# A change to a kernel

A Trainium2 kernel in raw Bass. Each change is traced through the code before it is run; then its result is given, and at the end why.

## The inputs

From the reference program:

~~~python
D_MODEL = 1024
BATCH = 1
SEQ = 512
DEPTH = 1
HEAD_DIM = 64
N_Q_HEADS = D_MODEL // HEAD_DIM
N_KV_HEADS = N_Q_HEADS // 4
D_CONV = D_MODEL
CONV_WIDTH = 3
WINDOW = 128
BLOCK = 128
D_FF = ((8 * D_MODEL // 3 + 127) // 128) * 128
EPS = 1e-6
SPLITS = [D_CONV, D_CONV, D_CONV,
          N_Q_HEADS * HEAD_DIM, N_KV_HEADS * HEAD_DIM, N_KV_HEADS * HEAD_DIM,
          D_MODEL, D_MODEL]
D_IN = sum(SPLITS)
kernel_name = "hybrid_gated_conv_swa_encoder_block"
_drawn_inputs = setup_inputs
def setup_inputs(seed: int = 0) -> dict:
    key = jax.random.key(seed)
    ks = jax.random.split(key, 16)
    nrm = jax.random.normal
    f32 = jnp.float32
    L, D = DEPTH, D_MODEL
    return {
        "x": nrm(ks[0], (BATCH, SEQ, D), f32),
        "c": nrm(ks[1], (BATCH, D), f32),
        "w_ada": nrm(ks[2], (L, D, 6 * D), f32) * (0.5 * D ** -0.5),
        "b_ada": nrm(ks[3], (L, 6 * D), f32) * 0.01,
        "norm1_gain": 1.0 + 0.02 * nrm(ks[4], (L, D), f32),
        "w_in": nrm(ks[5], (L, D, D_IN), f32) * D ** -0.5,
        "conv_w": nrm(ks[6], (L, CONV_WIDTH, D_CONV), f32) * CONV_WIDTH ** -0.5,
        "q_gain": 1.0 + 0.02 * nrm(ks[7], (L, HEAD_DIM), f32),
        "k_gain": 1.0 + 0.02 * nrm(ks[8], (L, HEAD_DIM), f32),
        "sink": 0.5 * nrm(ks[9], (L, N_Q_HEADS), f32),
        "w_o": nrm(ks[10], (L, D, D), f32) * D ** -0.5,
        "norm2_gain": 1.0 + 0.02 * nrm(ks[11], (L, D), f32),
        "w_up": nrm(ks[12], (L, D, 2 * D_FF), f32) * D ** -0.5,
        "ffn_conv_w": nrm(ks[13], (L, CONV_WIDTH, D_FF), f32) * CONV_WIDTH ** -0.5,
        "ffn_conv_b": 0.01 * nrm(ks[14], (L, D_FF), f32),
        "w_down": nrm(ks[15], (L, D_FF, D), f32) * D_FF ** -0.5,
    }
def setup_inputs(seed=0):
    import zlib
    import numpy as np
    out = dict(_drawn_inputs(seed))
    spreads = {}
    factors = {'b_ada': 4.606,
     'norm1_gain': 7.692,
     'q_gain': 200.0,
     'k_gain': 200.0,
     'sink': 8.0,
     'norm2_gain': 64.0,
     'ffn_conv_b': 200.0}
    for name, (base, spread) in spreads.items():
        noise = np.random.default_rng([zlib.crc32(name.encode()), seed]).standard_normal(out[name].shape)
        drawn = base * np.exp(spread * noise) if base else spread * noise
        out[name] = __import__('jax').numpy.asarray(drawn.astype(out[name].dtype))
    for name, factor in factors.items():
        out[name] = (out[name] * factor).astype(out[name].dtype)
    return out
~~~

## The kernel

This version passes the check below. Parts that the changes do not touch are left out, as marked.

~~~python
import concourse.bass as bass
from concourse import mybir
from contextlib import ExitStack
import numpy as np
class Tally:
    def __init__(self, eng, sem):
        self.eng, self.sem, self.n, self.turn = eng, sem, 0, 0
    def enter(self, i, per):
        self.start, self.per, self.turn = self.n, per, i * per
    def leave(self, turns):
        assert self.n - self.start == self.per, (self.n - self.start, self.per)
        self.n, self.turn = self.start + turns * self.per, 0
# ... lines 13 to 15 left out
    def link(self, ins):
        self.inc(ins)
        self.eng.wait_ge(self.sem, self.turn + self.n)
def encoder_block(nc, x, c, w_ada, b_ada, norm1_gain, w_in, conv_w, q_gain, k_gain, sink, w_o,
                  norm2_gain, w_up, ffn_conv_w, ffn_conv_b, w_down, out):
    fp32, f32r = mybir.dt.float32, mybir.dt.float32r
    ALU, ACT, AX = mybir.AluOpType, mybir.ActivationFunctionType, mybir.AxisListType
    MUL, ADD, SUB, MAX = ALU.mult, ALU.add, ALU.subtract, ALU.max
    P = 128
    S, D = x.shape[1], x.shape[2]
    KT = D // P
    NB = S // P
    HD = q_gain.shape[1]
    H = D // HD
    KV = H // 4
    HG = H // KV
    FF = w_down.shape[1]
    FT = FF // P
    PC = 2 * P
    EPS = 1e-6
    BAND = 3 * P
    MASKED = -1e35
    GELU_C, GELU_S = 0.044715, float(np.sqrt(2 / np.pi))
    RS = 1.0 / np.sqrt(HD)
    COL_B, COL_C, COL_U, COL_Q = 0, D, 2 * D, 3 * D
    COL_K = 4 * D
    COL_V = COL_K + KV * HD
    COL_GA = COL_V + KV * HD
# ... lines 44 to 50 left out
    CH = [8, 8, FT - 16]
    P_END = P_DOWN + len(CH) * (D // PC)
    PA_C, PA_B, PA_G1, PA_G2, PA_CW = 0, KT, 7 * KT, 8 * KT, 9 * KT
    PA_QG, PA_KG = 12 * KT, 12 * KT + 1
    ROWS1 = 12 * KT + 2
    PA_FW, PA_FB = ROWS1, ROWS1 + 3 * FT
# ... lines 57 to 62 stand in the diff
    out_v = out[0].rearrange("(b p) n -> p b n", p=P)
    ctx = ExitStack()
    with ctx:
        def sb(name, shape, dt=fp32, into=ctx):
            return into.enter_context(nc.sbuf_tensor(name, shape, dt))
        def sem(name):
            return ctx.enter_context(nc.semaphore(name))
        h_hi = sb("h_hi", [P, KT, S], f32r)
        h_lo = sb("h_lo", [P, KT, S], f32r)
        xT = sb("xT", [P, KT, S])
        w_raw = sb("w_raw", [P, 2, 8, PC])
        w_hi = sb("w_hi", [P, 2, 2, 8, P], f32r)
        w_lo = sb("w_lo", [P, 2, 2, 8, P], f32r)
        par = sb("par", [P, ROWS1 + ROWS2])
        mod = sb("mod", [P, 6 * KT])
        amp = sb("amp", [P, 2, KT])
        c_act = sb("c_act", [P, 2, KT])
        ident = sb("ident", [P, P])
        ones = sb("ones", [P, P])
        sink_b = sb("sink_b", [P, H])
        ndist = sb("ndist", [P, BAND])
        st = sb("st", [P, 8, 16])
        sm = sb("sm", [P, 7, NB, HG])
        a_buf = sb("a_buf", [P, 2, S])
        b_buf = sb("b_buf", [P, 2, S])
        y_buf = sb("y_buf", [P, 2, S])
        pad_f = sb("pad_f", [P, 2 * (S + 2)])
        pad = [pad_f[:, u * (S + 2):(u + 1) * (S + 2)] for u in range(2)]
        start = ExitStack()
        x_nat = sb("x_nat", [P, NB, D], into=start)
# ... lines 93 to 98 stand in the diff
        k_st = sb("k_st", [P, 2, KV, S], f32r, into=mixer)
        v_nat = sb("v_nat", [P, NB, KV * HD], into=mixer)
        q_st = sb("q_st", [P, HG, S], f32r, into=mixer)
        v_hi = sb("v_hi", [P, NB, 2, HD], f32r, into=mixer)
        v_lo = sb("v_lo", [P, NB, 2, HD], f32r, into=mixer)
        bias = sb("bias", [P, HG, BAND], into=mixer)
        prob = sb("prob", [P, 2, HG, BAND], into=mixer)
        pt_hi = sb("pt_hi", [P, 2, HG * P], f32r, into=mixer)
        pt_lo = sb("pt_lo", [P, 2, HG * P], f32r, into=mixer)
        ada = sb("ada", [P, 2, D], into=mixer)
        acc = sb("acc", [P, D], into=mixer)
        mixer.close()
        k_nat = prob[:, 0, :, :].rearrange("p h j -> p (h j)")[:, 0:NB * KV * HD]
        k_sq = prob[:, 1, :, :].rearrange("p h j -> p (h j)")[:, 0:NB * KV * HD]
        k_T = merged[:, 0:2, :]
        channel = ExitStack()
        g_hi = sb("g_hi", [P, FT, S], f32r, into=channel)
        g_lo = sb("g_lo", [P, FT, S], f32r, into=channel)
        channel.close()
        par_rows = w_raw[:, 1, :, :].rearrange("p k n -> p (k n)")
        bank = [ctx.enter_context(nc.psum_tensor(f"bank{i}", [P, S], fp32)) for i in range(8)]
        SC, TB, OB, MB = (2, 3), (4, 5), 6, 7
        par_in, sink_in = sem("par_in"), sem("sink_in")
        c_in = sem("c_in")
        x_in = [sem(f"x_in{b}") for b in range(NB)]
        ada0_in = [sem(f"ada0_in{k}") for k in range(RING)]
# ... lines 125 to 127 left out
        const_done = sem("const_done")
        dist_done = sem("dist_done")
        bias_done = sem("bias_done")
        hi_ready = sem("hi_ready")
        lo_ready = sem("lo_ready")
        units_done = sem("units_done")
        par_t, par_c = sem("par_transposed"), sem("par_copied")
# ... lines 135 to 140 stand in the diff
        var_ready, root_ready = sem("var_ready"), sem("root_ready")
        kn_ready, kt_done, kh_done, kl_done = sem("k_normed"), sem("k_transposed"), sem("k_high"), sem("k_low")
        g_act, g_dve = sem("drained_by_act"), sem("drained_by_dve")
        score_free, t_free, o_free, m_free = sem("score_free"), sem("t_free"), sem("o_free"), sem("m_free")
# ... lines 145 to 158 left out
        act_done, dve_done, pool_done = sem("act_steps"), sem("dve_steps"), sem("pool_steps")
# ... lines 160 to 164 left out
        block = ctx.enter_context(nc.Block())
        @block.sync
        def _(sp):
            def load(i, per, n, src):
# ... lines 169 to 184 stand in the diff
            load(None, 0, 1, wi[:, :, COL_V:COL_V + PC])
            with sp.Fori(1, KV + 1) as g1:
                g = g1 - 1
# ... lines 188 to 194 stand in the diff
                load(None, 0, P_WO + n, wo[:, :, n * PC:(n + 1) * PC])
            with sp.Fori(1, FF // PC + 1) as j1:
                j = j1 - 1
                for n in range(2):
                    load(j, 2, P_UP + n, wu[:, :, bass.ds(j1 * PC + (n * FF - PC), PC)])
            with sp.Fori(1, 3) as i1:
# ... lines 201 to 205 left out
        def _(pool):
            steps = Tally(pool, pool_done)
            def low(i, per, n):
                for u in range(2):
                    pool.wait_ge(hi_ready, at(i, 2 * per, 2 * n + u + 1))
                    pool.tensor_tensor(w_lo[:, n % 2, u], w_raw[:, n % 2, :, u * P:(u + 1) * P],
                                       w_hi[:, n % 2, u], SUB).then_inc(lo_ready, 1)
            steps.link(pool.memset(ident[:, :], 0.0))
            pool.affine_select(out=ident[:, :], in_=ident[:, :], compare_op=ALU.not_equal, fill=1.0, base=0,
                               pattern=[[-1, P]], channel_multiplier=1).then_inc(const_done, 1)
            pool.memset(ones[:, :], 1.0).then_inc(const_done, 1)
            pool.iota(ndist[:, :], pattern=[[-1, BAND]], base=P, channel_multiplier=1,
                      allow_small_or_imprecise_dtypes=True).then_inc(const_done, 1)
            pool.wait_ge(dist_done, 1)
            steps.link(pool.affine_select(out=ndist[:, :], in_=ndist[:, :], compare_op=ALU.is_ge, fill=MASKED,
                                          base=2 * P, pattern=[[-1, BAND]], channel_multiplier=1))
# ... lines 222 to 232 stand in the diff
                    if n == 5:
                        pool.wait_ge(score_free, g * (NB * HG) + (NB * HG + 2))
                    low(g, NM, P_MIX + n + 1)
                    if n == 5:
                        pool.tensor_scalar(bias[:, :, :], bias[:, :, :], 2.0 ** (-8 * HG // H), 1.0,
                                           MUL, MUL).then_inc(bias_done, 1)
            for k in range(KT - 2):
                pool.wait_ge(m_hi, k + 1)
                pool.tensor_tensor(h_lo[:, k, :], merged[:, k, :], h_hi[:, k, :], SUB).then_inc(m_lo, 1)
            for n in range(P_WO + 1, P_UP + 2):
                low(None, 0, n)
            with pool.Fori(0, FF // PC) as j:
                for n in range(2):
                    low(j, 2, P_UP + n + 2)
            for n in range(P_DOWN + 2, P_END):
                low(None, 0, n)
        @block.scalar
        def _(act):
            steps = Tally(act, act_done)
            def high(i, per, n, units=(0, 1)):
                act.wait_ge(w_in_slot[n % 2], at(i, 16 * per // 2, 16 * (n // 2) + 16))
                if n >= 2:
                    act.wait_ge(units_done, at(i, 2 * per, 2 * n - 2))
# ... lines 256 to 276 stand in the diff
                               accum_out=st[:, 0, b:b + 1]).then_inc(x_sq, 1)
            roots = 0
            def root(i, per, n, cols, src, dst):
                act.wait_ge(var_ready, at(i, per, n + 1))
                act.activation(st[:, dst, 0:cols], st[:, src, 0:cols], ACT.Sqrt).then_inc(root_ready, 1)
            root(None, 0, 0, NB, 1, 2)
            for m in range(KT):
                act.wait_ge(xt_done, m + 1)
# ... lines 285 to 295 stand in the diff
            for b in range(NB):
                act.activation(k_nat[:, b * PC:(b + 1) * PC], bank[b][:, 0:PC], ACT.Copy).then_inc(g_act, 1)
            high(None, 0, 2)
            root(None, 0, 1, NB * KV, 1, 2)
            act.wait_ge(units_done, 4)
            act.activation(v_nat[:, 2, :], bank[6][:, 0:PC], ACT.Copy).then_inc(o_free, 1)
            for j in range(KV):
                act.wait_ge(score_free, j // 2 + 1)
                a = (j % 2) * HD
                for o in range(2):
                    act.activation(k_st[o * HD:(o + 1) * HD, 0, j, :], k_T[a:a + HD, j // 2, :],
                                   ACT.Copy).then_inc(kh_done, 1)
            with act.Fori(0, KV) as g:
# ... lines 309 to 311 left out
                def query(u):
                    unit(u)
                    act.wait_ge(mix_free, g * 2 + 2)
                    act.activation(y_buf[:, u, :], bank[u][:, :], ACT.Copy).then_inc(g_act, 1)
                    act.wait_ge(g_act, g * 8 + (NB + u + 1))
                    for o in range(2):
                        r = slice(o * HD, (o + 1) * HD)
                        act.activation(q_st[r, 2 * u + o, :], y_buf[r, u, :], ACT.Copy).then_inc(q_hi, 1)
                def squares(u):
                    act.wait_ge(ssq_done, g * 2 + (u + 1))
                    act.activation(b_buf[:, u, :], bank[TB[u]][:, :], ACT.Square).then_inc(q_sq, 1)
                def conv_c(u):
                    unit(2 + u)
                    act.activation(a_buf[:, u, :], bank[u][:, :], ACT.Copy).then_inc(g_act, 1)
                def exps(b):
                    w = BAND if 0 < b < NB - 1 else 2 * P
                    act.wait_ge(shift_ready, g * NB + (b + 1))
                    for h in range(HG):
                        act.activation(prob[:, b % 2, h, 0:w], prob[:, b % 2, h, 0:w], ACT.Exp,
                                       bias=sm[:, 1, b, h:h + 1], accum_out=sm[:, 3, b, h:h + 1]).then_inc(exp_done, 1)
                    act.activation(sm[:, 4, b, :], sm[:, 2, b, :], ACT.Exp).then_inc(exp_done, 1)
                def turned_high(ts):
                    for t in ts:
                        act.wait_ge(t_done, g * NT + (t + 1))
                        act.activation(pt_hi[:, t % 2, :], bank[TB[t % 2]][:, :], ACT.Copy).then_inc(pt_h, 1)
                def heads_out(b):
                    act.wait_ge(pv_done, g * NB + (b + 1))
                    for o in range(2):
                        r = slice(o * HD, (o + 1) * HD)
                        act.activation(y_buf[r, :, b * P:(b + 1) * P],
                                       bank[OB][r, :].rearrange("p (u o q) -> p u o q", u=2, o=2)[:, :, o, :],
                                       ACT.Copy, scale=0.5).then_inc(o_free, 1)
                def gate(n):
# ... lines 345 to 347 left out
                    act.activation(b_buf[:, n % 2, :], bank[n % 2][:, :], ACT.Tanh, scale=0.5).then_inc(g_act, 1)
# ... lines 349 to 376 left out
                gate(10)
                heads_out(3)
                gate(11)
            act.wait_ge(units_done, 2 * P_WO)
# ... lines 381 to 386 stand in the diff
                    if f in (4, 5):
                        act.wait_ge(b_free, f - 3)
                    else:
                        act.wait_ge(x2_done, f + 1 if f < 4 else f - 1)
                    if f >= 2:
                        act.wait_ge(sum_done, max(f - 2, 1))
                    act.activation(b_buf[:, f % 2, :], xT[:, f, :],
# ... lines 394 to 396 left out
            for f in range(KT):
                act.wait_ge(t2_done, f + 1)
                act.activation(h_hi[:, f, :], a_buf[:, f % 2, :], ACT.Identity,
                               bias=mod[:, 3 * KT + f:3 * KT + f + 1]).then_inc(h2_h, 1)
            with act.Fori(0, FF // PC) as j:
                U = 2 * P_UP
                for u in range(2):
                    act.wait_ge(units_done, j * 4 + (U + u + 1))
                    act.activation(pad[u][:, 1:S + 1], bank[2 + u][:, :], ACT.Copy).then_inc(a_free, 1)
                high(j, 2, P_UP + 2)
                for u in range(2):
                    act.wait_ge(conv_done, j * 2 + (u + 1))
                    act.activation(b_buf[:, u, :], a_buf[:, u, :], ACT.Square).then_inc(f_sq, 1)
                for u in range(2):
                    act.wait_ge(z_done, j * 2 + (u + 1))
                    act.activation(b_buf[:, u, :], b_buf[:, u, :], ACT.Tanh,
                                   scale=GELU_C * GELU_S).then_inc(f_th, 1)
                high(j, 2, P_UP + 3)
            def store(q):
# ... lines 416 to 418 left out
                for u in range(2):
                    act.wait_ge(yt_done, 2 * q + u + 1)
                    act.activation(stage[:, :, u * P:(u + 1) * P],
                                   bank[4 + 2 * (q % 2) + u][:, :].rearrange("p (b n) -> p b n", b=NB),
                                   ACT.Copy).then_inc(a_free, 1)
                act.wait_ge(a_free, 2 + 2 * FF // PC + 2 * q + 2)
                act.dma_start(out_v[:, :, q * PC:(q + 1) * PC], stage).then_inc(out_dma[q % 2], 16)
            stages = [b_buf[:, :, :].rearrange("p u s -> p (u s)").rearrange("p (b n) -> p b n", b=NB),
# ... lines 427 to 440 left out
        def _(pe):
# ... lines 442 to 445 left out
            pe.wait_ge(const_done, 1)
            pe.wait_ge(c_in, 16)
            pe.transpose(bank[5][:, 0:KT], par_rows[0:KT, 0:P], ident[0:KT, 0:KT]).then_inc(c_t, 1)
            for b in range(NB):
                pe.wait_ge(x_in[b], 16)
            for m in range(KT):
                if m >= 4:
                    pe.wait_ge(xt_out, m - 3)
                for b in range(NB):
                    mm = pe.transpose(bank[m % 4][:, b * P:(b + 1) * P], x_nat[:, b, m * P:(m + 1) * P], ident[:, :])
                mm.then_inc(xt_done, 1)
                if m == 3:
# ... lines 458 to 473 stand in the diff
                    for b in range(NB):
                        dst = bank[4 * n + b][:, 0:PC].rearrange("p (u n) -> p u n", u=2)
                        t = slice(b * P, (b + 1) * P)
                        mm = three(dst, h_hi[:, k, t], h_lo[:, k, t], w_hi[:, n, :, k, :], w_lo[:, n, :, k, :],
# ... lines 478 to 488 stand in the diff
            pe.wait_ge(kn_ready, 1)
            for f in range(2):
                for b in range(NB):
                    mm = pe.transpose(bank[SC[f]][:, b * P:(b + 1) * P],
                                      k_nat[:, b * PC + f * P:b * PC + (f + 1) * P], ident[:, :])
                mm.then_inc(kt_done, 1)
            with pe.Fori(0, KV) as g:
                def unit_waits(n):
                    pe.wait_ge(lo_ready, g * (2 * NM) + (2 * P_MIX + n + 1))
# ... lines 498 to 501 left out
                def unit_half(n, a):
                    s, u = (n // 2) % 2, n % 2
                    for k in range(4 * a, 4 * a + 4):
                        mm = three(bank[u][:, :], w_hi[:, s, u, k, :], w_lo[:, s, u, k, :],
                                   h_hi[:, k, :], h_lo[:, k, :], k == 0, k == KT - 1)
                    if a:
                        mm.then_inc(units_done, 1)
                def query_turn(u):
                    pe.wait_ge(g_act, g * 8 + (NB + u + 1))
                    pe.wait_ge(t_free, g * NT + 2)
                    for b in range(NB):
                        mm = pe.transpose(bank[TB[u]][:, b * P:(b + 1) * P], y_buf[:, u, b * P:(b + 1) * P],
                                          ident[:, :])
                    mm.then_inc(ssq_done, 1)
                def scores(b, hs):
                    j0, j1 = max(b - 1, 0) * P, min(b + 2, NB) * P
                    for h in hs:
# ... lines 519 to 521 left out
                        for p in range(2):
                            mm = pe.matmul(dst, q_st[:, h, b * P:(b + 1) * P],
                                           k_st[:, p, bass.ds(g, 1), j0:j1].rearrange("p a n -> p (a n)"),
                                           start=(p == 0), stop=(p == 1))
                        mm.then_inc(s_done, 1)
                def turn(b, i):
# ... lines 528 to 530 left out
                    for h in range(HG):
                        mm = pe.transpose(bank[TB[t % 2]][:, h * P:(h + 1) * P],
                                          prob[:, b % 2, h, i * P:(i + 1) * P], ident[:, :])
                    mm.then_inc(t_done, 1)
                def values(b, i):
# ... lines 536 to 539 left out
                        pe.wait_ge(o_free, g * (2 * NB) + (2 * b + 1))
                    kb = max(b - 1, 0) + i
                    last = i == len(TS[b]) - 1
                    mm = three(bank[OB][:, :], v_hi[:, kb], v_lo[:, kb], pt_hi[:, t % 2, :], pt_lo[:, t % 2, :],
                               i == 0, last)
# ... lines 545 to 551 stand in the diff
                                          acc[:, (a * HT + f) * P:(a * HT + f + 1) * P], ident[:, :])
                    mm.then_inc(mod_done, 1)
                for slot in range(4 * NM):
                    if slot in (3, 5):
                        query_turn((slot - 3) // 2)
# ... lines 557 to 578 left out
            def tile_k(n, u, k, dst, rhs, k_off, first, last):
                return three(bank[dst][:, :], w_hi[:, n % 2, u, k, :], w_lo[:, n % 2, u, k, :],
                             rhs[0][:, k_off + k, :], rhs[1][:, k_off + k, :], first, last)
            def arriving(i, per, n, banks, rhs, arrival):
                pe.wait_ge(lo_ready, at(i, 2 * per, 2 * n + 2))
                for k in range(KT):
                    pe.wait_ge(*arrival(k))
                    for u in range(2):
                        mm = tile_k(n, u, k, banks[u], rhs, 0, k == 0, k == KT - 1)
                        if k == KT - 1:
                            mm.then_inc(units_done, 1)
            def pair(i, per, n, banks, rhs, kn=8, k_off=0, first=True, last=True):
                for u in range(2):
                    pe.wait_ge(lo_ready, at(i, 2 * per, 2 * n + u + 1))
                    for k in range(kn):
                        mm = tile_k(n, u, k, banks[u], rhs, k_off, first and k == 0, last and k == kn - 1)
                    mm.then_inc(units_done, 1)
# ... lines 596 to 601 left out
            for b in range(NB):
                mm = pe.transpose(bank[0][:, b * P:(b + 1) * P], y_buf[:, 0, b * P:(b + 1) * P], ident[:, :])
            mm.then_inc(ss_done, 1)
            pe.wait_ge(diag_done, NB)
            pe.matmul(bank[1][:, :], ones[:, :], y_buf[:, 1, :], start=True, stop=True).then_inc(r_done, 1)
# ... lines 607 to 611 left out
            with pe.Fori(0, 2) as i:
                def turn_out(q):
                    for u in range(2):
                        pe.wait_ge(ffn_tiles, i * 4 + (FT + 2 * q + u + 1))
                        pe.wait_ge(a_free, i * 4 + (2 + FT - 2 + 2 * q))
                        for b in range(NB):
                            mm = pe.transpose(bank[4 + 2 * q + u][:, b * P:(b + 1) * P],
                                              (a_buf, y_buf)[q][:, u, b * P:(b + 1) * P], ident[:, :])
                        mm.then_inc(yt_done, 1)
                for q in range(2):
                    for cc in range(3):
                        if cc == 0:
                            pe.wait_ge(ffn_tiles, i * 4 + (FT - 2 + 2 * q))
                        if cc == 2:
                            pe.wait_ge(ffn_tiles, FT)
# ... lines 627 to 632 left out
        def _(dve):
            steps = Tally(dve, dve_done)
            def rsqrt(i, per, n, cols, ss, scale, dst, fold=1.0):
                v, s, r, t = (st[:, m, 0:cols] for m in (1, 2, 3, 4))
                dve.tensor_scalar(v, ss, scale, EPS, MUL, ADD).then_inc(var_ready, 1)
                dve.wait_ge(root_ready, at(i, per, n + 1))
                steps.link(dve.reciprocal(r, s))
                steps.link(dve.tensor_tensor(t, r, r, MUL))
                steps.link(dve.tensor_tensor(t, t, v, MUL))
                steps.link(dve.tensor_scalar(t, t, -0.5 * fold, 1.5 * fold, MUL, ADD))
                steps.link(dve.tensor_tensor(dst, r, t, MUL))
            for u in range(2):
                dve.memset(pad_f[:, u * (S + 2):(u + 1) * (S + 2)], 0.0).then_inc(mix_free, 1)
            dve.wait_ge(const_done, 3)
            steps.link(dve.tensor_scalar(a_buf[:, 0, 0:BAND], ndist[:, :], -1.0, None, MUL))
            dve.tensor_tensor(ndist[:, :], ndist[:, :], a_buf[:, 0, 0:BAND], ALU.min).then_inc(dist_done, 1)
            dve.wait_ge(c_th, 1)
            steps.link(dve.scalar_tensor_tensor(c_act[:, 0, :], c_act[:, 1, :], 1.0, bank[5][:, 0:KT], ADD, MUL))
            steps.link(dve.tensor_scalar(c_act[:, 0, :], c_act[:, 0, :], 0.5, None, MUL))
            dve.wait_ge(x_sq, NB)
            rsqrt(None, 0, 0, NB, st[:, 0, 0:NB], 1.0 / D, st[:, 5, 0:NB])
            for b in range(NB):
                dve.tensor_scalar(y_buf[:, 1, b * P:(b + 1) * P], ident[:, :], st[:, 5, b:b + 1], None,
                                  MUL).then_inc(xd_done, 1)
            def gemv0(n):
                a, k = n // KT, n % KT
                dve.wait_ge(ada0_in[n % RING], 16 * (n // RING) + 16)
# ... lines 660 to 666 stand in the diff
            def normed(k):
                dve.wait_ge(xt_out, k + 1)
                dve.wait_ge(xr_done, 1)
                steps.inc(dve.tensor_tensor(hT[:, k, :], xT[:, k, :], bank[4][:, :], MUL))
# ... lines 671 to 708 stand in the diff
            rsqrt(None, 0, 1, NB * KV, st[:, 0, 0:NB * KV], 1.0 / HD, st[:, 6, :])
            dve.tensor_tensor(k_nat.rearrange("p (a d) -> p a d", d=HD), k_nat.rearrange("p (a d) -> p a d", d=HD),
                              st[:, 6, :].unsqueeze(2).to_broadcast([P, NB * KV, HD]), MUL).then_inc(kn_ready, 1)
            dve.wait_ge(units_done, 4)
            for b, done in ((0, t_free), (1, t_free), (3, m_free)):
                dve.tensor_copy(v_nat[:, b, :], bank[4 + b][:, 0:PC]).then_inc(done, 1)
            for f in range(2):
                dve.wait_ge(kt_done, f + 1)
                dve.tensor_scalar(k_T[:, f, :], bank[SC[f]][:, :], par[:, PA_KG:PA_KG + 1], par[:, PA_QG:PA_QG + 1],
                                  MUL, MUL).then_inc(score_free, 1)
            dve.wait_ge(score_free, 2)
            for j in range(KV):
                a = (j % 2) * HD
                dve.wait_ge(kh_done, 2 * j + 2)
                for o in range(2):
                    dve.tensor_tensor(k_st[o * HD:(o + 1) * HD, 1, j, :], k_T[a:a + HD, j // 2, :],
                                      k_st[a:a + HD, 0, j, :], SUB).then_inc(kl_done, 1)
# ... lines 726 to 729 left out
            dve.wait_ge(sink_in, 16)
            with dve.Fori(0, KV) as g:
                steps.enter(g, STEPS)
                def gemv(k):
                    dve.wait_ge(ada_in[k % 2], g * (8 * KT) + (16 * (k // 2) + 16))
# ... lines 735 to 741 stand in the diff
                def stage_values():
                    v = v_nat[:, :, bass.ds(g * HD, HD)]
                    for o in range(2):
                        steps.inc(dve.tensor_scalar(v_hi[:, :, o, :], v, 1.0, None, MUL))
                    dve.wait_ge(dve_done, steps.turn + steps.n)
                    for o in range(2):
                        dve.tensor_tensor(v_lo[:, :, o, :], v, v_hi[:, :, o, :], SUB).then_inc(v_staged, 1)
                def query_low(u):
                    dve.wait_ge(q_hi, g * HG + (2 * u + 2))
                    for o in range(2):
                        r, w = slice(o * HD, (o + 1) * HD), slice((1 - o) * HD, (2 - o) * HD)
                        dve.tensor_tensor(q_st[w, 2 * u + o, :], y_buf[r, u, :], q_st[r, 2 * u + o, :],
                                          SUB).then_inc(q_lo, 1)
                def query_sums(u):
                    dve.wait_ge(q_sq, g * 2 + (u + 1))
                    steps.link(dve.tensor_reduce(st[:, 0, :].rearrange("p (b h) -> p b h", b=NB)[:, :, 2 * u:2 * u + 2],
                                                 b_buf[:, u, :].rearrange("p (b h d) -> p b h d", b=NB, h=2),
                                                 AX.X, ADD))
                def query_norm():
                    rsqrt(g, 1, 2, NB * HG, st[:, 0, :], 1.0 / HD, sm[:, 6, :, :].rearrange("p b h -> p (b h)"), RS)
                def ada_sums(a):
                    dve.wait_ge(mod_done, g * 2 + (4 + a + 1))
                    dve.tensor_reduce(st[:, 7, a * HT:(a + 1) * HT],
                                      bank[MB][:, :].rearrange("p (f n) -> p f n", n=P), AX.X, ADD).then_inc(m_free, 1)
                def take(b, hs):
                    w = P * len(TS[b])
                    c0 = P if b == 0 else 0
                    for h in hs:
# ... lines 770 to 772 left out
                        dve.scalar_tensor_tensor(prob[:, b % 2, h, 0:w], bank[SC[h % 2]][:, 0:w], sm[:, 6, b, h:h + 1],
                                                 bias[:, h, c0:c0 + w], MUL, ADD).then_inc(score_free, 1)
                def shift(b):
                    w = P * len(TS[b])
                    dve.wait_ge(score_free, g * (NB * HG) + (b * HG + HG + 2))
                    steps.link(dve.tensor_reduce(sm[:, 0, b, :], prob[:, b % 2, :, 0:w], AX.X, MAX))
                    steps.link(dve.tensor_tensor(sm[:, 0, b, :], sm[:, 0, b, :], sink_b[:, bass.ds(g * HG, HG)], MAX))
                    steps.link(dve.tensor_scalar(sm[:, 1, b, :], sm[:, 0, b, :], -1.0, None, MUL))
                    dve.tensor_tensor(sm[:, 2, b, :], sm[:, 1, b, :], sink_b[:, bass.ds(g * HG, HG)],
                                      ADD).then_inc(shift_ready, 1)
                def normalise(b):
                    w = P * len(TS[b])
                    dve.wait_ge(exp_done, g * (NB * (HG + 1)) + (b + 1) * (HG + 1))
                    steps.link(dve.tensor_tensor(sm[:, 5, b, :], sm[:, 3, b, :], sm[:, 4, b, :], ADD))
                    steps.link(dve.reciprocal(sm[:, 5, b, :], sm[:, 5, b, :]))
# ... lines 788 to 790 left out
                def turned_low(ts):
                    for t in ts:
                        dve.wait_ge(pt_h, g * NT + (t + 1))
                        dve.tensor_tensor(pt_lo[:, t % 2, :], bank[TB[t % 2]][:, :], pt_hi[:, t % 2, :],
                                          SUB).then_inc(t_free, 1)
# ... lines 796 to 799 left out
                def taps(u):
                    def w(tap):
                        return par[:, bass.ds(g * 2 + (PA_CW + tap * KT + u), 1)]
                    dve.wait_ge(g_dve, g * 4 + (u + 1))
                    steps.link(dve.tensor_scalar(a_buf[:, u, :], pad[u][:, 0:S], w(0), None, MUL))
                    for tap in (1, 2):
                        steps.link(dve.scalar_tensor_tensor(a_buf[:, u, :], pad[u][:, tap:tap + S], w(tap),
                                                            a_buf[:, u, :], MUL, ADD))
# ... lines 808 to 811 left out
                def gate_a(u):
                    dve.wait_ge(g_dve, g * 4 + (u + 3))
                    dve.wait_ge(g_act, g * 8 + (NB + 5 + u))
                    dve.scalar_tensor_tensor(a_buf[:, u, :], b_buf[:, u, :], 1.0, a_buf[:, u, :],
                                             ADD, MUL).then_inc(ma_done, 1)
                def merge(u):
                    dve.wait_ge(g_act, g * 8 + (NB + 7 + u))
                    dve.wait_ge(ma_done, g * 2 + (u + 1))
                    steps.link(dve.scalar_tensor_tensor(b_buf[:, u, :], b_buf[:, u, :], 1.0, y_buf[:, u, :], ADD, MUL))
                    dve.tensor_tensor(merged[:, bass.ds(g * 2 + u, 1), :].rearrange("p a n -> p (a n)"),
                                      b_buf[:, u, :], a_buf[:, u, :], ADD).then_inc(mix_free, 1)
# ... lines 823 to 868 left out
                steps.link(dve.tensor_tensor(mod[:, bass.ds(g * KT + 2 * KT, KT)], st[:, 7, 0:KT],
                                             par[:, bass.ds(g * KT + (PA_B + 2 * KT), KT)], ADD))
# ... lines 871 to 874 left out
            steps.link(dve.scalar_tensor_tensor(amp[:, 1, :], mod[:, 4 * KT:5 * KT], 1.0, par[:, PA_G2:PA_G2 + KT],
                                                ADD, MUL))
            for k in range(KT - 2, KT):
                dve.wait_ge(m_hi, k + 1)
                dve.tensor_tensor(h_lo[:, k, :], merged[:, k, :], h_hi[:, k, :], SUB).then_inc(m_lo_dve, 1)
            for f in range(KT):
                dve.wait_ge(units_done, 2 * P_WO + f + 1)
                dve.scalar_tensor_tensor(xT[:, f, :], bank[f][:, :], mod[:, 2 * KT + f:2 * KT + f + 1], xT[:, f, :],
                                         MUL, ADD).then_inc(b_free if f in (4, 5) else x2_done, 1)
                if f >= 1:
# ... lines 885 to 889 left out
                    square_add(dve, g_, sum_done, y_buf, b_buf, ADD)
            dve.wait_ge(x2_sq, KT - 2)
            square_add(dve, KT - 1, sum_done, y_buf, b_buf, ADD)
            dve.wait_ge(ss_done, 1)
            steps.link(dve.tensor_reduce(st[:, 0, 0:NB], bank[0][:, :].rearrange("p (b n) -> p b n", n=P), AX.X, ADD))
            rsqrt(None, 0, 2 + KV, NB, st[:, 0, 0:NB], 1.0 / D, st[:, 5, 0:NB])
# ... lines 896 to 899 left out
            def h2_low(f):
                dve.wait_ge(h2_h, f + 1)
                dve.scalar_tensor_tensor(h_lo[:, f, :], a_buf[:, f % 2, :], mod[:, 3 * KT + f:3 * KT + f + 1],
                                         h_hi[:, f, :], ADD, SUB).then_inc(h2_ready, 1)
# ... lines 904 to 911 left out
            with dve.Fori(0, FF // PC) as j:
                steps.enter(j, STEPS_UP)
                for u in range(2):
# ... lines 915 to 920 left out
                    dve.scalar_tensor_tensor(a_buf[:, u, :], pad[u][:, 2:S + 2], w(PA_FW + 2 * FT), a_buf[:, u, :],
                                             MUL, ADD).then_inc(conv_done, 1)
                for u in range(2):
                    dve.wait_ge(f_sq, j * 2 + (u + 1))
                    dve.scalar_tensor_tensor(b_buf[:, u, :], b_buf[:, u, :], 1.0 / GELU_C, a_buf[:, u, :],
                                             ADD, MUL).then_inc(z_done, 1)
# ... lines 927 to 933 left out
                for u in range(2):
# ... lines 935 to 938 left out
                    dve.tensor_tensor(lo, y_buf[:, u, :], hi, SUB).then_inc(ffn_tiles, 1)
                steps.leave(FF // PC)
            with dve.Fori(0, 2) as i:
                for q in range(2):
                    for u in range(2):
                        f = 2 * q + u
                        dve.wait_ge(units_done, i * 12 + (2 * P_DOWN + 6 * q + 4 + u + 1))
                        dve.scalar_tensor_tensor((a_buf, y_buf)[q][:, u, :], bank[2 * q + u][:, :],
                                                 mod[:, bass.ds(i * 4 + (5 * KT + f), 1)],
                                                 xT[:, bass.ds(i * 4 + f, 1), :].rearrange("p a n -> p (a n)"),
                                                 MUL, ADD).then_inc(ffn_tiles, 1)
def square_add(dve, f, sum_done, y_buf, b_buf, ADD):
    if f == 0:
        return
    if f == 1:
        ins = dve.tensor_tensor(y_buf[:, 0, :], b_buf[:, 0, :], b_buf[:, 1, :], ADD)
    else:
        dve.wait_ge(sum_done, f - 1)
        ins = dve.tensor_tensor(y_buf[:, 0, :], y_buf[:, 0, :], b_buf[:, f % 2, :], ADD)
# ... lines 958 to 976 left out
~~~

## The check

Each version is built for the chip and then run in the instruction-level simulator with its race detector on. The run must end, and the outputs must be finite and agree with the reference within bounds. A version can fail by a data race, a semaphore race, a deadlock, NaN or inf, wrong values, a read of memory that it has not written, or a refusal by the build. The simulator fills memory that was never written with NaN and refuses most reads of bytes that still belong to an earlier tile. The race detector takes semaphore waits and drains, with what follows from them, as order. Queue order serves between TensorE's matmuls and transposes, except in the row-tile case below; on another engine it does not order a compute instruction's write after an earlier compute instruction's read, whatever the distance. It also counts as data races, when nothing orders them, two engines on one PSUM bank and 32-partition quadrant, reads included; two matmuls from different row tiles of one tiling mode into one bank and quadrant; and two Pool instructions in which different Q7 cores both read or both write the same 16 partitions, the cores being counted from each operand's start partition. A wait on an engine's compute instruction covers its earlier compute instructions. Most reads of SBUF or PSUM bytes last written under another tensor's name are refused, padding included.

## Change 1, to the kernel above

~~~diff
--- before.py
+++ after.py
@@ -57,6 +57,10 @@
     ROWS2 = 4 * FT
     HT = KT // 2
     RING = 8
+    PE_CHUNKS = [[1, 3, 5, 7], [1, 3]]
+    PE_ADA = [a * KT + k for a in range(2) for k in PE_CHUNKS[a]]
+    DVE_ADA = [n for n in range(2 * KT) if n not in PE_ADA]
+    G0 = len(DVE_ADA)
     def k_rows(w):
         return w[0].rearrange("(k p) n -> p k n", p=P)
     wi, wo, wu, wd = k_rows(w_in), k_rows(w_o), k_rows(w_up), k_rows(w_down)
@@ -93,6 +97,7 @@
         hT = sb("hT", [P, KT, S], into=start)
         ada0 = sb("ada0", [P, RING, 2, D // 2], into=start)
         acc0 = sb("acc0", [P, 2, 2, D // 2], into=start)
+        c_b = sb("c_b", [P, HT, P], into=start)
         start.close()
         mixer = ExitStack()
         merged = sb("merged", [P, KT, S], into=mixer)
@@ -135,6 +140,7 @@
         c_t, c_th = sem("c_transposed"), sem("c_tanh")
         x_sq = sem("x_squared")
         xd_done, xr_done = sem("x_diag"), sem("x_rstd_spread")
+        cb_done, pe_ada, mod_read, amp_done = sem("c_spread"), sem("ada_used_by_pe"), sem("mod_read"), sem("amp_done")
         xt_done, xt_out = sem("x_transposed"), sem("xt_copied")
         gemv_done, mod_done = sem("gemv_done"), sem("mod_summed")
         h_f, h_h, h_ready = sem("h_float"), sem("h_high"), sem("h_ready")
@@ -169,16 +175,35 @@
                 if n >= 2:
                     sp.wait_ge(lo_ready, at(i, 2 * per, 2 * n - 2))
                 sp.dma_start(w_raw[:, n % 2, 0:src.shape[1], :], src).then_inc(w_in_slot[n % 2], 16)
+            def parameters():
+                rows = KT
+                for src, n in ((b_ada, 6 * KT), (norm1_gain, KT), (norm2_gain, KT), (conv_w[0], 3 * KT)):
+                    sp.dma_start(par_rows[rows:rows + n, 0:P],
+                                 src.rearrange("a (f p) -> (a f) p", p=P)).then_inc(par_in, 16)
+                    rows += n
+                for r, src in enumerate((q_gain, k_gain)):
+                    for a in range(2):
+                        sp.dma_start(par_rows[rows + r:rows + r + 1, a * HD:(a + 1) * HD], src).then_inc(par_in, 16)
+                sp.dma_start(par_rows[0:3 * FT, P:2 * P],
+                              ffn_conv_w[0].rearrange("a (f p) -> (a f) p", p=P)).then_inc(par_in, 16)
+                sp.dma_start(par_rows[3 * FT:4 * FT, P:2 * P],
+                              ffn_conv_b.rearrange("a (f p) -> (a f) p", p=P)).then_inc(par_in, 16)
+                sp.dma_start(sink_b[:, :], sink.to_broadcast([P, H])).then_inc(sink_in, 16)
             sp.dma_start(par_rows[0:KT, 0:P], c.rearrange("a (f p) -> (a f) p", p=P)).then_inc(c_in, 16)
             for b in range(NB):
                 sp.dma_start(x_nat[:, b, :], x[0, b * P:(b + 1) * P, :]).then_inc(x_in[b], 16)
             for n in range(2 * KT):
                 a, k = n // KT, n % KT
-                if n >= RING:
-                    sp.wait_ge(gemv_done, n - RING + 1)
+                m = n - RING
+                if m in PE_ADA:
+                    sp.wait_ge(pe_ada, PE_ADA.index(m) + 1)
+                elif m >= 0:
+                    sp.wait_ge(gemv_done, DVE_ADA.index(m) + 1)
                 sp.dma_start(ada0[:, n % RING],
                              w_ada[0, k * P:(k + 1) * P, 0:2 * D].rearrange("p (s n) -> p s n", s=2)[
                                  :, :, a * (D // 2):(a + 1) * (D // 2)]).then_inc(ada0_in[n % RING], 16)
+                if n == 3:
+                    parameters()
                 if n == 5:
                     load(None, 0, 0, wi[:, :, COL_K:COL_K + PC])
             sp.wait_ge(par_t, 2)
@@ -188,7 +213,7 @@
                 for n in range(NM):
                     load(g, NM, P_MIX + n, wi[:, :, bass.ds(g1 * PC + (MIX[n] - PC), PC)])
                     for k in ([], [], [0, 1, 2, 3], [4, 5, 6], [7], [])[n]:
-                        sp.wait_ge(gemv_done, g * KT + (2 * KT + k - 1))
+                        sp.wait_ge(gemv_done, g * KT + (G0 + k - 1))
                         sp.dma_start(ada[:, k % 2, :],
                                      w_ada[0, k * P:(k + 1) * P, bass.ds(g1 * D + D, D)]).then_inc(ada_in[k % 2], 16)
             for n in range(D // PC):
@@ -222,11 +247,11 @@
             steps.link(pool.affine_select(out=ndist[:, :], in_=ndist[:, :], compare_op=ALU.is_ge, fill=MASKED,
                                           base=0, pattern=[[1, BAND]], channel_multiplier=-1))
             low(None, 0, 0)
-            low(None, 0, 1)
             pool.wait_ge(h_ready, KT)
             for h in range(HG):
                 slope = float(np.float32(2.0 ** (-8.0 * (h + 1) / H)))
                 pool.tensor_scalar(bias[:, h, :], ndist[:, :], slope, 1.0, MUL, MUL).then_inc(bias_done, 1)
+            pool.wait_ge(lo_ready, 4)
             low(None, 0, 2)
             with pool.Fori(0, KV) as g:
                 for n in range(NM):
@@ -256,21 +281,12 @@
                 for u in units:
                     act.activation(w_hi[:, n % 2, u], w_raw[:, n % 2, :, u * P:(u + 1) * P],
                                    ACT.Copy).then_inc(hi_ready, 1)
-            rows = KT
-            for src, n in ((b_ada, 6 * KT), (norm1_gain, KT), (norm2_gain, KT), (conv_w[0], 3 * KT)):
-                act.dma_start(par_rows[rows:rows + n, 0:P],
-                              src.rearrange("a (f p) -> (a f) p", p=P)).then_inc(par_in, 16)
-                rows += n
-            for r, src in enumerate((q_gain, k_gain)):
-                for a in range(2):
-                    act.dma_start(par_rows[rows + r:rows + r + 1, a * HD:(a + 1) * HD], src).then_inc(par_in, 16)
-            act.dma_start(par_rows[0:3 * FT, P:2 * P],
-                          ffn_conv_w[0].rearrange("a (f p) -> (a f) p", p=P)).then_inc(par_in, 16)
-            act.dma_start(par_rows[3 * FT:4 * FT, P:2 * P],
-                          ffn_conv_b.rearrange("a (f p) -> (a f) p", p=P)).then_inc(par_in, 16)
-            act.dma_start(sink_b[:, :], sink.to_broadcast([P, H])).then_inc(sink_in, 16)
             act.wait_ge(c_t, 1)
             act.activation(c_act[:, 1, :], bank[5][:, 0:KT], ACT.Tanh, scale=0.5).then_inc(c_th, 1)
+            def table_of_roots():
+                act.activation(st[:, 7, 0:1], ones[:, 0:1], ACT.Sqrt)
+            act.wait_ge(const_done, 2)
+            table_of_roots()
             for b in range(NB):
                 act.wait_ge(x_in[b], 16)
                 act.activation(hT[:, 2 * b:2 * b + 2, :].rearrange("p k n -> p (k n)"), x_nat[:, b, :], ACT.Square,
@@ -285,11 +301,19 @@
                 act.activation(xT[:, m, :], bank[m % 4][:, :], ACT.Copy).then_inc(xt_out, 1)
             for t, (r0, n) in enumerate(((0, ROWS1), (ROWS1, ROWS2))):
                 act.wait_ge(par_t, t + 1)
-                act.activation(par[:, r0:r0 + n], bank[6 + t][:, 0:n], ACT.Copy).then_inc(par_c, 1)
+                act.activation(par[:, r0:r0 + n], bank[5][:, (t + 1) * P:(t + 1) * P + n], ACT.Copy).then_inc(par_c, 1)
             high(None, 0, 0)
-            for k in range(KT):
+            def h_high(k):
                 act.wait_ge(h_f, k + 1)
                 act.activation(h_hi[:, k, :], hT[:, k, :], ACT.Copy).then_inc(h_h, 1)
+            for a in range(2):
+                act.wait_ge(amp_done, a + 1)
+                for k in range(a * HT, (a + 1) * HT):
+                    act.activation(hT[:, k, :], hT[:, k, :], ACT.Identity, bias=mod[:, k:k + 1],
+                                   scale=amp[:, 0, k:k + 1]).then_inc(h_f, 1)
+                    if k > a * HT:
+                        h_high(k - 1)
+                h_high((a + 1) * HT - 1)
             high(None, 0, 1)
             act.wait_ge(units_done, 2)
             act.wait_ge(h_ready, KT)
@@ -381,6 +405,7 @@
             for k in range(KT):
                 act.wait_ge(mix_free, k + 3)
                 act.activation(h_hi[:, k, :], merged[:, k, :], ACT.Copy).then_inc(m_hi, 1)
+            table_of_roots()
             for n in range(D // PC):
                 high(None, 0, P_WO + n + 1)
                 for f in (2 * n, 2 * n + 1):
@@ -458,16 +483,27 @@
                     pe.wait_ge(const_done, 2)
                     pe.wait_ge(xd_done, NB)
                     pe.matmul(bank[4][:, :], ones[:, :], y_buf[:, 1, :], start=True, stop=True).then_inc(xr_done, 1)
+            def ada_product(n):
+                a, k = n // KT, n % KT
+                pe.wait_ge(ada0_in[n % RING], 16 * (n // RING) + 16)
+                for s in range(2):
+                    mm = pe.matmul(bank[6 + s][:, :], c_b[:, k // 2, :], ada0[:, n % RING, s, :],
+                                   start=(k == PE_CHUNKS[a][0]), stop=False)
+                mm.then_inc(pe_ada, 1)
+            def mod_totals(a):
+                pe.wait_ge(gemv_done, sum(n < (a + 1) * KT for n in DVE_ADA))
+                for s in range(2):
+                    pe.matmul(bank[6 + s][:, :], ones[:, :], acc0[:, a, s, :], start=False,
+                              stop=True).then_inc(mod_done, 1)
+            pe.wait_ge(cb_done, HT)
+            for n in PE_ADA[:2]:
+                ada_product(n)
             pe.wait_ge(par_in, 16 * 10)
             for t, n in enumerate((ROWS1, ROWS2)):
-                pe.transpose(bank[6 + t][:, 0:n], par_rows[0:n, t * P:(t + 1) * P], ident[0:n, 0:n]).then_inc(par_t, 1)
-            def mod_turn(a):
-                pe.wait_ge(gemv_done, (a + 1) * KT)
-                for s in range(2):
-                    for f in range(HT):
-                        mm = pe.transpose(bank[6 + s][:, f * P:(f + 1) * P], acc0[:, a, s, f * P:(f + 1) * P],
-                                          ident[:, :])
-                    mm.then_inc(mod_done, 1)
+                pe.transpose(bank[5][:, (t + 1) * P:(t + 1) * P + n], par_rows[0:n, t * P:(t + 1) * P],
+                             ident[0:n, 0:n]).then_inc(par_t, 1)
+            for n in PE_ADA[2:4]:
+                ada_product(n)
             def token_major(n, ks):
                 for k in ks:
                     pe.wait_ge(h_ready, k + 1)
@@ -478,11 +514,13 @@
                                    k == 0, k == KT - 1)
                         if k == KT - 1 and b >= 2:
                             mm.then_inc(units_done, 1)
-            pe.wait_ge(par_c, 2)
-            mod_turn(0)
+            mod_totals(0)
+            pe.wait_ge(mod_read, 2)
+            for n in PE_ADA[4:]:
+                ada_product(n)
             pe.wait_ge(lo_ready, 2)
             token_major(0, range(HT))
-            mod_turn(1)
+            mod_totals(1)
             token_major(0, range(HT, KT))
             pe.wait_ge(lo_ready, 4)
             token_major(1, range(KT))
@@ -545,7 +583,7 @@
                     if last:
                         mm.then_inc(pv_done, 1)
                 def ada_turn(a):
-                    pe.wait_ge(gemv_done, g * KT + 3 * KT)
+                    pe.wait_ge(gemv_done, g * KT + (G0 + KT))
                     pe.wait_ge(m_free, g * 2 + (a + 1))
                     for f in range(HT):
                         mm = pe.transpose(bank[MB][:, f * P:(f + 1) * P],
@@ -660,7 +698,7 @@
                 if k == 0:
                     ins = dve.tensor_scalar(acc0[:, a], ada0[:, n % RING], c_act[:, 0, 0:1], None, MUL)
                 else:
-                    dve.wait_ge(gemv_done, n)
+                    dve.wait_ge(gemv_done, DVE_ADA.index(n))
                     ins = dve.scalar_tensor_tensor(acc0[:, a], ada0[:, n % RING], c_act[:, 0, k:k + 1], acc0[:, a],
                                                    MUL, ADD)
                 ins.then_inc(gemv_done, 1)
@@ -671,38 +709,45 @@
             def mods(a):
                 for s in range(2):
                     dve.wait_ge(mod_done, 2 * a + s + 1)
+                    dve.tensor_tensor(b_buf[:, s, :].rearrange("p (f n) -> p f n", n=P),
+                                      bank[6 + s][:, :].rearrange("p (f n) -> p f n", n=P),
+                                      ident[:, :].unsqueeze(1).to_broadcast([P, HT, P]), MUL).then_inc(mod_read, 1)
+                for s in range(2):
+                    dve.wait_ge(mod_read, 2 * a + s + 1)
                     steps.inc(dve.tensor_reduce(mod[:, s * KT + a * HT:s * KT + (a + 1) * HT],
-                                                bank[6 + s][:, :].rearrange("p (f n) -> p f n", n=P), AX.X, ADD))
+                                                b_buf[:, s, :].rearrange("p (f n) -> p f n", n=P), AX.X, ADD))
                 dve.wait_ge(dve_done, steps.n)
                 m2, b2 = (t.rearrange("p (s k) -> p s k", s=2)[:, :, a * HT:(a + 1) * HT]
                           for t in (mod[:, 0:2 * KT], par[:, PA_B:PA_B + 2 * KT]))
                 dve.wait_ge(par_c, 2)
                 steps.link(dve.tensor_tensor(m2, m2, b2, ADD))
-                steps.link(dve.scalar_tensor_tensor(amp[:, 0, a * HT:(a + 1) * HT],
-                                                    mod[:, KT + a * HT:KT + (a + 1) * HT], 1.0,
-                                                    par[:, PA_G1 + a * HT:PA_G1 + (a + 1) * HT], ADD, MUL))
+                dve.scalar_tensor_tensor(amp[:, 0, a * HT:(a + 1) * HT], mod[:, KT + a * HT:KT + (a + 1) * HT], 1.0,
+                                         par[:, PA_G1 + a * HT:PA_G1 + (a + 1) * HT], ADD, MUL).then_inc(amp_done, 1)
             def h_low(k):
                 dve.wait_ge(h_h, k + 1)
                 dve.tensor_tensor(h_lo[:, k, :], hT[:, k, :], h_hi[:, k, :], SUB).then_inc(h_ready, 1)
-            def modulate(a):
-                for k in range(a * HT, (a + 1) * HT):
-                    dve.tensor_scalar(hT[:, k, :], hT[:, k, :], amp[:, 0, k:k + 1], mod[:, k:k + 1],
-                                      MUL, ADD).then_inc(h_f, 1)
-                    if k > a * HT:
-                        h_low(k - 1)
-                h_low((a + 1) * HT - 1)
-            for n in range(KT):
+            for k in range(HT):
+                dve.tensor_scalar(c_b[:, k, :], ones[:, :], c_act[:, 0, 2 * k + 1:2 * k + 2], None,
+                                  MUL).then_inc(cb_done, 1)
+            for n in DVE_ADA[:HT]:
                 gemv0(n)
-                if n >= HT:
-                    normed(n - HT)
+                normed(n)
+                normed(n + 1)
+            dve.wait_ge(dve_done, steps.n)
             mods(0)
-            modulate(0)
-            for n in range(KT, 2 * KT):
+            for n in DVE_ADA[HT:HT + 2]:
                 gemv0(n)
-                if n < KT + HT:
-                    normed(n - HT)
+            for k in range(HT):
+                h_low(k)
+            for n in DVE_ADA[HT + 2:]:
+                gemv0(n)
             mods(1)
-            modulate(1)
+            for k in range(HT, KT):
+                h_low(k)
+            for u in range(2):
+                dve.wait_ge(hi_ready, 2 + u + 1)
+                dve.tensor_tensor(w_lo[:, 1, u], w_raw[:, 1, :, u * P:(u + 1) * P], w_hi[:, 1, u],
+                                  SUB).then_inc(lo_ready, 1)
             dve.wait_ge(g_act, NB)
             steps.link(dve.tensor_tensor(k_sq, k_nat, k_nat, MUL))
             steps.link(dve.tensor_reduce(st[:, 0, :], k_sq.rearrange("p (a d) -> p a d", d=HD), AX.X, ADD))
@@ -735,7 +780,7 @@
                     if k == 0:
                         ins = dve.tensor_scalar(acc[:, :], ada[:, 0, :], c_act[:, 0, 0:1], None, MUL)
                     else:
-                        dve.wait_ge(gemv_done, g * KT + (2 * KT + k))
+                        dve.wait_ge(gemv_done, g * KT + (G0 + k))
                         ins = dve.scalar_tensor_tensor(acc[:, :], ada[:, k % 2, :], c_act[:, 0, k:k + 1], acc[:, :],
                                                        MUL, ADD)
                     ins.then_inc(gemv_done, 1)
~~~

### Trace

1. Hunks in order.
- Constants: `PE_ADA` = [1,3,5,7,9,11], `DVE_ADA` = [0,2,4,6,8,10,12,13,14,15], `G0` = 10.
- New `c_b` [P,4,128] in `start`; new semaphores `cb_done`, `pe_ada`, `mod_read`, `amp_done`.
- SP: parameter DMAs move here after n == 3; the `ada0` slot waits split between `pe_ada` and `gemv_done`.
- SP, PE `ada_turn`, DVE `gemv`: the offset `2 * KT` becomes `G0`.
- Pool: `low(None, 0, 1)` is removed; `wait_ge(lo_ready, 4)` is added.
- ACT: the DMAs go; `table_of_roots` writes `st[:, 7, 0:1]`, twice; `par` is copied from `bank[5]`; ACT modulates `hT`.
- PE: `ada_product` and `mod_totals` accumulate in banks 6 and 7; the parameter transposes go to `bank[5]`; the wait `par_c` 2 is dropped.
- DVE: `mods` goes through `b_buf`; `c_b` is built; new order of `gemv0`, `normed`, `h_low`; DVE computes `w_lo[:, 1]`.

2. Counts on `gemv_done`. The prologue increments 10 times. `mod_totals(0)` waits for 4 (n = 0,2,4,6) and `mod_totals(1)` for 10. SP slot reuse: n = 8 waits `gemv_done` 1, n = 9 waits `pe_ada` 1, n = 14 waits `gemv_done` 4, n = 15 waits `pe_ada` 4. Each names the reader of slot n − 8. `gemv0(12)` waits for 6, the increment of n = 10. In the loop, g = 0, k = 1 waits 11 and g = 3, k = 7 waits 41. These agree.

3. `normed` on DVE. The loop `for n in DVE_ADA[:HT]` runs n = 0,2,4,6 with `normed(n)` and `normed(n + 1)`, so k = 0..7 is covered once. The `steps` increments of `normed` and `mods` were 8 plus 4 per `mods`; they are now 8 plus 3 per `mods`, counted by the Tally itself. `dve.wait_ge(dve_done, steps.n)` precedes `amp_done`, so the ACT write of `hT[:, k]` follows `normed(k)`.

4. `bank[5]`, first use. DVE reads `bank[5][:, 0:KT]` for `c_act` with `steps.link`, then increments `cb_done`; PE waits `cb_done` 4 before the parameter transposes. ACT's Tanh read precedes `c_th`, which DVE awaits. Those reads are ordered before the new writes.

5. `bank[5]`, the two parameter transposes. PE issues, with only `par_in` awaited ahead of both:
- t = 0 writes `bank[5][:, 128:226]` (ROWS1 = 98) and increments `par_t` to 1;
- t = 1 writes `bank[5][:, 256:344]` (ROWS2 = 88) and increments `par_t` to 2.

ACT runs `act.wait_ge(par_t, t + 1)` and then copies. For t = 0 it waits for 1 only and reads `bank[5][:, 128:226]` on all 128 partitions. Does anything order this read against PE's t = 1 write? PE has no wait between the two transposes, so the read is not before the write. Is it after? ACT's earlier waits are `c_t`, `const_done`, `x_in`, `var_ready` and `xt_done` up to 8. All those PE increments come before the parameter transposes in PE's program. `var_ready` 1 comes from DVE before any `mods`. ACT's `wait_ge(par_t, 2)` comes only after the first copy is issued. No chain leads from the t = 1 transpose to the t = 0 copy.

6. Is that a conflict with disjoint columns? The old code used `bank[6 + t]`, one bank per transpose, so the pair never shared a bank. Now both sit in bank 5 on all four quadrants. The Trainium skill, page "PSUM — Partial Sum Buffer", states that two engines on one bank and quadrant collide even at different addresses, and the check counts the same pair as a data race. TensorE writing columns 256..343 and ScalarE reading columns 128..225 of bank 5 are unordered: a bank conflict. The lack of order lies in the semaphores and holds on every schedule.

7. What is met before it? The first `table_of_roots` writes `st[:, 7, 0:1]` from `ones` after `const_done` 2. Pool increments `const_done` in program order from one engine, so 2 covers the memset of `ones`. Later ACT instructions with increments cover the write before `ada_sums` touches `st[:, 7]`. `c_b` is written by DVE after `const_done` 3 and the linked `c_act`; all four planes are written before `cb_done` 4. `ada_product(1)` waits `ada0_in[1]` 16, and its operands are fp32 in SBUF, as in the `ones` matmul into `bank[4]`, with 512 columns, one bank. `c_b` adds 2 KiB to `start`, a small growth.

8. Deadlock in the prologue? SP issues the parameters after n = 3 without waits. PE needs `cb_done`, which DVE gives before any `gemv0`. `normed(7)` needs `xt_out` 8, and ACT gives that before waiting on `par_t`. `gemv0(10)` needs slot 2 reloaded after `gemv_done` 2. `gemv0(12)` follows `h_low(0..3)`, which need `h_h`; ACT reaches those after `amp_done` 1 and `high(0)`, whose load comes at n == 5. `mod_totals(1)` needs n = 15, loaded after `pe_ada` 4. `high(1)` needs `par_t` 2 on SP. No cycle appears.

9. Banks 6 and 7. Group a = 0 starts at k = 1 with `start=True` and ends in `mod_totals(0)`. Group a = 1 starts at n = 9 after `mod_read` 2. `mods(0)` reads `bank[6]` after `mod_done` 1 while PE writes `bank[7]`, a different bank. `token_major(1)` writes banks 4..7 after `h_ready` 8 and `lo_ready` 4, both of which follow `mods(1)`. Values: each row of `c_b.T @ ada0` holds the sum over partitions, `ones.T @ acc0` adds the DVE part, and the `ident` mask picks the diagonal. Chunks 1,3,5,7 use `c_b[:, k // 2]` = `c_act[2(k//2)+1]`, the right column.

10. Dropped `pe.wait_ge(par_c, 2)`. `bank[5]` is next written in `token_major(1)`, after `h_ready`, which follows `mods(0)` and its `dve.wait_ge(par_c, 2)`. The order survives through DVE.

11. `lo_ready`. Pool gives 1 and 2, DVE gives 3 and 4 after `hi_ready` 3 and 4. The guard in `high(1)` applies only for n ≥ 2. DVE's increments follow `h_low(7)`; `mods(1)` waits `mod_done` 3, which PE gives after `lo_ready` 2. So Pool's increments come first, and Pool waits for 4 before `low(2)`.

12. Second `table_of_roots`. It writes `st[:, 7, 0:1]` after the waits `mix_free` up to 10. DVE reads `st[:, 7, 0:KT]` at the end of the last trip. Whether that read precedes the last `merge` is decided in lines left out. It would in any case come far later than step 6.

13. Weighing. The unordered pair of step 5 and 6 is certain and sits in the prologue: PE's second transpose into `bank[5]` against ACT's first copy out of it. The `st[:, 7]` write of step 12 is only possible and later. Counts, values and waits elsewhere close. The forecast is a data race, a PSUM bank conflict on `bank[5]`.

Verdict before the run: it fails with a data race (chance of passing: 5 in 100).

### Result

The version failed with a data race.

~~~text
PsumBankConflict: PSUM bank conflict (core 0): Activation READ(bank5) and the earlier PE WRITE(bank5) both use PSUM bank 5, partitions 0-31, and nothing orders them: the earlier instruction is PE instruction #40 and engine Activation is only synchronized with PE instructions through #39.
Prior Instruction I-1055 :  PE Matmult out=[dt.float32@bank5_set+256:[[512, 128], [1, 88]]] in=[dt.float32@ident_set:[[128, 88], [1, 88]], dt.float32@w_raw_set+2176:[[4096, 88], [1, 128]]] start_tensor_calc=True stop_tensor_calc=True is_transpose=True tile_size=(128, 128) tile_position=(0, 0)  update:S[par_transposed]++1
Current Instruction I-547 : ACT Activation wait:S[par_transposed]>=1 out=[dt.float32@par_set:[[186, 128], [1, 98]]] in=[dt.float32@bank5_set+128:[[512, 128], [1, 98]], 0, 1, 0] func=ActivationFunctionType.Copy  update:S[par_copied]++1
~~~

## Trying a fix

Steps 5 and 6 found it: PE #40 is the `t = 1` transpose at `bank5+256`; the ACT read at +128 waits only for `par_transposed` 1, hence #39. ACT must await both. Step 12's possible overlap on `st[:, 7, 0:1]` is removed by using column `KT`.

~~~diff
--- before.py
+++ after.py
@@ -285,5 +285,5 @@
             act.activation(c_act[:, 1, :], bank[5][:, 0:KT], ACT.Tanh, scale=0.5).then_inc(c_th, 1)
             def table_of_roots():
-                act.activation(st[:, 7, 0:1], ones[:, 0:1], ACT.Sqrt)
+                act.activation(st[:, 7, KT:KT + 1], ones[:, 0:1], ACT.Sqrt)
             act.wait_ge(const_done, 2)
             table_of_roots()
@@ -301,5 +301,5 @@
                 act.activation(xT[:, m, :], bank[m % 4][:, :], ACT.Copy).then_inc(xt_out, 1)
             for t, (r0, n) in enumerate(((0, ROWS1), (ROWS1, ROWS2))):
-                act.wait_ge(par_t, t + 1)
+                act.wait_ge(par_t, 2)
                 act.activation(par[:, r0:r0 + n], bank[5][:, (t + 1) * P:(t + 1) * P + n], ACT.Copy).then_inc(par_c, 1)
             high(None, 0, 0)
~~~

Waiting for 2 puts both copies after both transposes. PE issues the transposes with no wait between them, so no cycle arises, and the next write of `bank[5]` still follows `par_c` through DVE. Column 8 of `st[:, 7]` lies inside the 16 and no printed line reads it; a use in left-out lines is unlikely. What remains is a second fault hidden behind the first, in the new bank 6 and 7 sums or the shared `lo_ready`; both close on paper. Chance of passing: 85 in 100.

The patched version passed the check.

The run confirms the first edit: both copies now follow both transposes, which cures the fault (not run on a chip). ACT's first copy gives up its overlap with the second transpose, as one bank requires. ACT need not be the side that waits: a wait of PE for `par_c` 1 before the second transpose would order the pair too (not run). The move to column `KT` is a precaution resting on left-out lines. No other printed place shows the slip.

## Why change 1 failed

The rule is that two engines must not use one PSUM bank and quadrant unordered, even at disjoint columns; the Trainium skill, page "PSUM — Partial Sum Buffer", states it for the chip. Before the change the same `act.wait_ge(par_t, t + 1)` was protected by `bank[6 + t]`, one bank per transpose.

A chip would be harmed wherever the two overlap in time: by that page, a collision error and likely wrong values in `par` (not run).

The trace in hindsight. The forecast was right, and steps 5 and 6 decided it. One phrase in step 5 is false: "with only `par_in` awaited ahead of both"; PE also waits for `cb_done` 4 and for `ada0_in` in `ada_product` just before. None of these lies between the transposes, so the finding stands. Step 12 rested on left-out lines; the patched version writes another column of `st[:, 7]`.

To carry over. When a change packs PSUM outputs that had a bank each into column ranges of one bank, recheck every access of another engine to that bank: it must be ordered, before or after, against every TensorE write to the same bank and quadrant, not only against the write of the columns it uses.
